# A change to a kernel

A Trainium2 kernel in raw Bass. Each change is traced through the code before it is run; then its result is given, and at the end why.

## The inputs

From the reference program:

~~~python
D_MODEL = 1024
BATCH = 1
SEQ = 512
DEPTH = 1
DEC_BATCH = 1
DEC_SEQ = 32
PAST_LEN = 256
CHUNK = 64
POOL_WIDTH = 512
POOL_GROUPS = 4
POOL_GROUP_DIM = POOL_WIDTH // POOL_GROUPS
POOL_WINDOWS = (2, 4, 8, 16)
POOL_STATE = max(POOL_WINDOWS) - 1
SB_HEADS = 8
SB_HEAD_DIM = 64
SB_WIDTH = SB_HEADS * SB_HEAD_DIM
Q_BLOCK = 128
D_FF = 4 * D_MODEL
PLE_DIM = 256
IN_WIDTH = POOL_WIDTH + 3 * SB_WIDTH + 2 * D_MODEL
EPS = 1e-6
kernel_name = "stickbreak_pool_hybrid_step"
_drawn_inputs = setup_inputs
def setup_inputs(seed: int = 0) -> dict:
    key = jax.random.key(seed)
    ks = jax.random.split(key, 24)
    f32 = jnp.float32
    def nrm(k, shape, scale):
        return jax.random.normal(k, shape, f32) * scale
    return {
        "x_prompt": nrm(ks[0], (BATCH, SEQ, D_MODEL), 1.0),
        "x_sample": nrm(ks[1], (DEC_BATCH, DEC_SEQ, D_MODEL), 1.0),
        "cache_k": nrm(ks[2], (DEPTH, DEC_BATCH, PAST_LEN, SB_HEADS, SB_HEAD_DIM), 1.0),
        "cache_v": nrm(ks[3], (DEPTH, DEC_BATCH, PAST_LEN, SB_HEADS, SB_HEAD_DIM), 1.0),
        "state_pool": nrm(ks[4], (DEPTH, DEC_BATCH, POOL_STATE, POOL_WIDTH), 1.0),
        "p_prompt": nrm(ks[5], (DEPTH, BATCH, SEQ, PLE_DIM), 1.0),
        "p_sample": nrm(ks[6], (DEPTH, DEC_BATCH, DEC_SEQ, PLE_DIM), 1.0),
        "g_mix": 1.0 + nrm(ks[7], (DEPTH, D_MODEL), 0.05),
        "w_in": nrm(ks[8], (DEPTH, D_MODEL, IN_WIDTH), D_MODEL ** -0.5),
        "b_gate": nrm(ks[9], (DEPTH, 2 * D_MODEL), 0.1),
        "w_pool_grp": nrm(ks[10], (DEPTH, POOL_GROUPS, POOL_GROUP_DIM, POOL_GROUP_DIM), POOL_GROUP_DIM ** -0.5),
        "pool_scale": 1.0 + nrm(ks[11], (DEPTH, POOL_WIDTH), 0.1),
        "w_pool_up": nrm(ks[12], (DEPTH, POOL_WIDTH, D_MODEL), POOL_WIDTH ** -0.5),
        "w_sb_up": nrm(ks[13], (DEPTH, SB_WIDTH, D_MODEL), SB_WIDTH ** -0.5),
        "w_out": nrm(ks[14], (DEPTH, D_MODEL, D_MODEL), D_MODEL ** -0.5),
        "g_mlp": 1.0 + nrm(ks[15], (DEPTH, D_MODEL), 0.05),
        "w_up": nrm(ks[16], (DEPTH, D_MODEL, D_FF), D_MODEL ** -0.5),
        "w_down": nrm(ks[17], (DEPTH, D_FF, D_MODEL), D_FF ** -0.5),
        "g_ple": 1.0 + nrm(ks[18], (DEPTH, D_MODEL), 0.05),
        "w_ple_gate": nrm(ks[19], (DEPTH, D_MODEL, D_MODEL), D_MODEL ** -0.5),
        "w_ple_proj": nrm(ks[20], (DEPTH, PLE_DIM, D_MODEL), PLE_DIM ** -0.5),
        "g_final": 1.0 + nrm(ks[21], (D_MODEL,), 0.05),
    }
def setup_inputs(seed=0):
    import zlib
    import numpy as np
    out = dict(_drawn_inputs(seed))
    spreads = {}
    factors = {'b_gate': 2.691, 'g_ple': 23.213}
    for name, (base, spread) in spreads.items():
        noise = np.random.default_rng([zlib.crc32(name.encode()), seed]).standard_normal(out[name].shape)
        drawn = base * np.exp(spread * noise) if base else spread * noise
        out[name] = __import__('jax').numpy.asarray(drawn.astype(out[name].dtype))
    for name, factor in factors.items():
        out[name] = (out[name] * factor).astype(out[name].dtype)
    return out
~~~

## The kernel

This version passes the check below. Parts that the changes do not touch are left out, as marked.

~~~python
from contextlib import ExitStack
import numpy as np
import concourse.bass as bass
from concourse import mybir
ALU = mybir.AluOpType
ACT = mybir.ActivationFunctionType
F32 = mybir.dt.float32
F32R = mybir.dt.float32r
P = 128
D_MODEL = 1024
SEQ = 512
DEC = 32
PAST = 256
TOK = SEQ + DEC
HALF = TOK // 2
HEADS = 8
DH = 64
PAIRS = HEADS * DH // P
GROUPS = 4
WINDOWS = (2, 4, 8, 16)
STATE = max(WINDOWS) - 1
D_FF = 4 * D_MODEL
PLE = 256
EPS = 1e-6
# ... lines 25 to 30 stand in the diff
CHUNKS = D_FF // D_MODEL
MLP_PER = 2 * KT
T_PLE = T_MLP + CHUNKS * MLP_PER
N_TILES = T_PLE + KT
W_RING = 4
# ... lines 36 to 44 stand in the diff
N_STAT2 = N_MLP + CHUNKS * MLP_PER + 1
N_PLE = N_STAT2
# ... lines 47 to 55 left out
PADW = STATE + SEQ + STATE + DEC
U_PROMPT = STATE
U_STATE = STATE + SEQ
U_SAMPLE = U_STATE + STATE
LOG_EXP = "natural_log_exp_and_others"
SIGMOID = "sigmoid_and_others"
# ... lines 62 to 84 left out
def hybrid_step_kernel(nc, w_tiles, x_t, p_t, ck_t, cv, state_t, w_grp, w_ple, vecs,
                       y_t, k_t, v_t, pool_t):
    ctx = ExitStack()
    with ctx:
        def sb(name, shape, dt=F32):
            return ctx.enter_context(nc.sbuf_tensor(name, shape, dt))
        def sem(name):
            return ctx.enter_context(nc.semaphore(name))
        raw = sb("raw", [P, RAW_RING, D_MODEL])
        w_hi = sb("w_hi", [P, W_RING, KT, P], F32R)
        w_lo = sb("w_lo", [P, W_RING, KT, P], F32R)
        a_hi = sb("a_hi", [P, KT * TOK], F32R)
        a_lo = sb("a_lo", [P, KT * TOK], F32R)
        b_hi = sb("b_hi", [P, KT * TOK], F32R)
        b_lo = sb("b_lo", [P, KT * TOK], F32R)
        xt = sb("xt", [P, KT, TOK])
        gates = sb("gates", [P, 2 * KT, TOK])
        rn = sb("rn", [P, TOK])
        ev = sb("ev", [P, 3, 576])
        upad = sb("upad", [P, GROUPS, PADW])
        ysb = sb("ysb", [P, PAIRS, TOK])
        work = sb("work", [P, Z_COLS])
        ckt = sb("ckt", [P, PAIRS, PAST])
        cvn = sb("cvn", [P, PAST // P, HEADS * DH])
        qbd = sb("qbd", [P, PAIRS, 2 * DEC])
        kst = sb("kst", [P, PAIRS, DEC])
        vst = sb("vst", [P, PAIRS, DEC])
        ident = sb("ident", [P, P])
        negtri = sb("negtri", [P, P], F32R)
# ... lines 114 to 120 stand in the diff
            vec[:, 4 * KT:6 * KT], vec[:, 6 * KT:6 * KT + GROUPS])
        def halves(ap):
            return ap.rearrange("p (a c) -> p a c", a=2)
        def cols(buf, k, lo=0, hi=TOK):
            return buf[:, k * TOK + lo:k * TOK + hi]
        def result(n):
            s = result_slot(n)
            return psum[:, 2 * s:2 * s + 2, 0:HALF]
        def pair_result(j, i):
            return result(j if isinstance(i, int) and i == 0 else S1_PER + j)
# ... lines 131 to 134 left out
        zs2_ps = psum[0:DEC, 5, 0:ZS]
        os_ps = psum[:, 6, 0:ZS]
# ... lines 137 to 144 stand in the diff
        acc = work[:, 0:TOK]
        var = work[:, TOK:2 * TOK]
        p_raw = gates[:, 0:2, :]
        wp_raw = gates[:, 2:6, 0:SEQ]
        pr_of, wp_of = 0, 2 * TOK
        taken = sem("taken")
        x_in = [sem(f"x_in{k}") for k in range(KT)]
        vec_in = sem("vec_in")
        grp_in = sem("grp_in")
# ... lines 154 to 159 stand in the diff
        full = sem("full")
        const_made = sem("const_made")
# ... lines 162 to 167 stand in the diff
        var_done = sem("var_done")
        log_done = sem("log_done")
# ... lines 170 to 191 left out
        mean_done = sem("mean_done")
        mhi_done = sem("mhi_done")
        mlo_done = sem("mlo_done")
# ... lines 195 to 198 left out
        sig_done = sem("sig_done")
# ... lines 200 to 208 left out
        psig_done = sem("psig_done")
        fin_done = sem("fin_done")
# ... lines 211 to 222 stand in the diff
                    sp.dma_start(raw[:, s, :], w_tiles[r * RAW_RING + s, :, :]).then_inc(raw_in[s], 16)
            for k in range(KT):
                sp.wait_ge(fin_done, k + 1)
                sp.dma_start(y_t[k, :, :], xt[:, k, :]).then_inc(out_done, 16)
            sp.wait_ge(out_done, 16 * KT)
        @block.gpsimd
        def _(pool):
# ... lines 230 to 232 left out
            for n in range(STATE + 1):
                pool.memset(invc[:, n:n + 1], 1.0 / (n + 1)).then_inc(const_made, 1)
            pool.memset(qbd[:, :, :], 0.0).then_inc(const_made, 1)
            pool.memset(upad[:, :, 0:STATE], 0.0).then_inc(const_made, 1)
            pool.wait_ge(base_made, 3)
            pool.affine_select(out=ident[:, :], in_=ident[:, :], compare_op=ALU.not_equal, fill=1.0,
                               base=0, pattern=[[-1, P]], channel_multiplier=1).then_inc(const_made, 1)
# ... lines 240 to 245 stand in the diff
                    pool.affine_select(out=d, in_=d, compare_op=ALU.is_gt, fill=0.0,
                                       base=0, pattern=[[1, P]], channel_multiplier=-1).then_inc(done, 1)
# ... lines 248 to 274 stand in the diff
            def input_hi(k, g):
                act.activation(cols(a_hi, k), xt[:, k, :], ACT.Copy, scale=g[:, k:k + 1]).then_inc(xhi_done, 1)
            def square(k, n0):
                if k >= 2:
                    act.wait_ge(sq_added, n0 + k - 1)
                act.activation(ev[:, 1 + k % 2, 0:TOK], xt[:, k, :], ACT.Square).then_inc(sq_done, 1)
            def root(nth):
                act.activation(ev[:, 1, 0:TOK], var, ACT.Ln).then_inc(log_done, 1)
                act.wait_ge(log_done, nth)
# ... lines 284 to 299 stand in the diff
            act.wait_ge(var_done, 1)
            root(1)
# ... lines 302 to 309 left out
            def stick_hi(hh, i):
                g = 2 * i + hh
                act.wait_ge(spm_done, g * QB + QB)
                act.activation(b_hi[:, SOF:SOF + Z_COLS], work[:, :], ACT.Copy).then_inc(shi_done, 1)
            def prob(hh, i):
                g = 2 * i + hh
                act.wait_ge(c_done, g + 1)
                act.activation(work[:, :], z_ps, ACT.Exp).then_inc(prob_done, 1)
            def prob_hi(hh, i):
                g = 2 * i + hh
                act.wait_ge(pm_done, g * QB + QB)
# ... lines 321 to 341 stand in the diff
                act.wait_ge(taken, 3 + i * S1_PER)
                act.dma_start(v_t[i, :, :], ev[:, 2, 0:TOK]).then_inc(kv_out[1], 16)
# ... lines 344 to 390 stand in the diff
            act.activation(work_s2, zs2_ps, ACT.Abs).then_inc(act_own, 1)
            act.wait_ge(act_own, 2 * HEADS + 2)
            act.activation(work_s, work_s, ACT.Exp, scale=-1.0).then_inc(act_own, 1)
            act.activation(work_s2, work_s2, ACT.Exp, scale=-1.0).then_inc(act_own, 1)
# ... lines 395 to 413 stand in the diff
                act.wait_ge(mix_done, m + 1)
                act.activation(cols(b_hi, m), gates[:, m, :], ACT.Copy).then_inc(bhi_done, 1)
            tables(LOG_EXP)
# ... lines 417 to 419 left out
            for m in range(KT):
                split(T_OUT + m + AHEAD)
                act.wait_ge(taken, N_OUT + m + 1)
# ... lines 423 to 465 left out
            for s in kv_out:
                act.wait_ge(s, 16 * PAIRS)
        @block.tensor
        def _(pe):
            def product(out, hi, lo, rhi, rlo, first, last, check=True):
                pe.matmul(out, hi, rhi, start=first, stop=False, skip_group_check=True)
                pe.matmul(out, hi, rlo, start=False, stop=False, skip_group_check=True)
                return pe.matmul(out, lo, rhi, start=False, stop=last, skip_group_check=True)
            def take(n, i=0, per=0):
# ... lines 475 to 484 stand in the diff
                                  start=(q == 0), stop=False, skip_group_check=True)
                    for h in range(2):
                        pe.matmul(base[:, h, :], w_hi[:, s, wk, :], cols(lo, k, h * HALF, (h + 1) * HALF),
                                  start=False, stop=False, skip_group_check=True)
                    for h in range(2):
                        mm = pe.matmul(base[:, h, :], w_lo[:, s, wk, :],
                                       cols(hi, k, h * HALF, (h + 1) * HALF),
                                       start=False, stop=(q == len(ks) - 1), skip_group_check=True)
                return mm
            def weights(t, i=0, per=0):
                pe.wait_ge(wlo_done, t + 1 + i * per)
# ... lines 496 to 505 stand in the diff
                    mm = pe.matmul(out[:, h, :], negone[:, :].bitcast(F32), acc[:, h * HALF:(h + 1) * HALF],
# ... lines 507 to 518 left out
            def sums(hh, i):
                g = 2 * i + hh
                pe.wait_ge(slo_done, g + 1)
                for b in range(QB):
                    for c in range(b, QB):
                        lhs = negtri if c == b else negone
                        z = z_ps[:, Z_OFF[b] + P * (c - b):Z_OFF[b] + Z_LEN[b]]
                        for part in (b_hi, b_lo):
                            mm = pe.matmul(z, lhs[:, :], part[:, SOF + Z_OFF[c]:SOF + Z_OFF[c] + Z_LEN[c]],
                                           start=False, stop=(c == QB - 1), skip_group_check=True)
                mm.then_inc(c_done, 1)
            def outputs(hh, i):
                g = 2 * i + hh
                pe.wait_ge(plo_done, g + 1)
                if hh == 0:
                    pe.wait_ge(vlo_done, i + 1)
                else:
                    pe.wait_ge(y_done, g)
                for b in range(QB):
                    vs = slice(VOF + P * b, VOF + P * (b + 1))
                    ps = slice(SOF + Z_OFF[b], SOF + Z_OFF[b] + Z_LEN[b])
                    mm = product(o_ps[:, P * b:SEQ], b_hi[:, vs], b_lo[:, vs], b_hi[:, ps], b_lo[:, ps],
                                 b == 0, b == QB - 1)
                mm.then_inc(o_done, 1)
# ... lines 543 to 549 left out
            def group(g):
# ... lines 551 to 554 left out
                pe.wait_ge(mlo_done, g + 1)
                wg = slice(GOF + g * P, GOF + (g + 1) * P)
                hi, lo = mean_part(0, g), mean_part(1, g)
# ... lines 558 to 560 left out
                mm.then_inc(full, 1)
            def pool_part(m):
# ... lines 563 to 601 stand in the diff
            pair(PAIRS - 1)
            for g in range(GROUPS):
# ... lines 604 to 609 stand in the diff
                for p in range(PAIRS):
                    pe.matmul(zs_ps[:, b * ZS + p * 2 * DEC:b * ZS + (p + 1) * 2 * DEC],
# ... lines 612 to 617 left out
            take(N_VS)
# ... lines 619 to 626 stand in the diff
                z = zs_ps[:, b * ZS:(b + 1) * ZS]
                pe.matmul(z, tri, work[:, b * ZS:(b + 1) * ZS], start=False, stop=False, skip_group_check=True)
                if b == 0:
                    pe.matmul(z, one, work[:, ZS:2 * ZS], start=False, stop=False, skip_group_check=True)
# ... lines 631 to 638 stand in the diff
                o = os_ps[:, p * 2 * DEC:(p + 1) * 2 * DEC]
                q = slice(p * 2 * DEC, (p + 1) * 2 * DEC)
                for b in range(2):
                    pe.matmul(o, cvn[:, b, P * p:P * (p + 1)], work[:, b * ZS:(b + 1) * ZS][:, q],
                              start=(b == 0), stop=False, skip_group_check=True)
# ... lines 644 to 650 stand in the diff
                weights(t)
# ... lines 652 to 654 left out
                dense(result(n), t % W_RING, [(k, m % 2 * 4 + k) for k in range(4)], A).then_inc(full, 1)
# ... lines 656 to 661 left out
            def mlp(c, j):
# ... lines 663 to 668 left out
                ready = None
                if isinstance(c, int) and c == 0 and j == 0:
                    ready = lambda k: (xlo_done, KT + k + 1)
                if j == KT:
                    ready = lambda k: (hlo_done, c * KT + (k + 1))
# ... lines 674 to 707 left out
        def _(dve):
            own = [0]
            def link(ins):
                own[0] += 1
                ins.then_inc(dve_own, 1)
                dve.wait_ge(dve_own, own[0])
            def split(t, i=0, per=0):
                s = t % W_RING
                dve.wait_ge(whi_done, t + 1 + i * per)
                dve.tensor_tensor(w_lo[:, s, :, :].rearrange("p k c -> p (k c)"), raw[:, t % RAW_RING, :],
                                  w_hi[:, s, :, :].rearrange("p k c -> p (k c)"), ALU.subtract).then_inc(wlo_done, 1)
            def input_lo(k, g, n0):
                dve.wait_ge(xhi_done, n0 + k + 1)
# ... lines 721 to 727 stand in the diff
                else:
                    dve.wait_ge(sq_added, n0 + k)
                    dve.tensor_tensor(acc, acc, e, ALU.add).then_inc(sq_added, 1)
            def embeddings_lo():
                dve.wait_ge(pt_done, 2)
                dve.tensor_tensor(b_lo[:, pr_of:pr_of + 2 * TOK].rearrange("p (k t) -> p k t", k=2), p_raw,
                                  b_hi[:, pr_of:pr_of + 2 * TOK].rearrange("p (k t) -> p k t", k=2),
                                  ALU.subtract).then_inc(ptlo_done, 1)
                dve.tensor_tensor(b_lo[:, wp_of:wp_of + 4 * SEQ].rearrange("p (k t) -> p k t", k=4), wp_raw,
                                  b_hi[:, wp_of:wp_of + 4 * SEQ].rearrange("p (k t) -> p k t", k=4),
                                  ALU.subtract).then_inc(ptlo_done, 1)
            def inverse_rms(sums, nth, signal):
                dve.tensor_scalar(halves(var), sums, -1.0 / D_MODEL, EPS, ALU.mult, ALU.add).then_inc(signal, 1)
# ... lines 741 to 743 left out
                link(dve.tensor_tensor(t, t, var, ALU.mult))
                link(dve.scalar_tensor_tensor(out=rn[:, :], in0=t, scalar=1.5, in1=r, op0=ALU.add, op1=ALU.mult))
# ... lines 746 to 760 stand in the diff
            split(3)
            dve.wait_ge(stat0, 1)
            inverse_rms(psum[:, 6:8, 0:HALF], 1, var_done)
            def stick(hh, i):
                g = 2 * i + hh
                dve.wait_ge(ln_done, g + 1)
                dve.scalar_tensor_tensor(out=work[:, :], in0=z_ps, scalar=0.0, in1=work[:, :],
                                         op0=ALU.max, op1=ALU.add).then_inc(sp_done, 1)
            def stick_lo(hh, i):
                dve.wait_ge(shi_done, 2 * i + hh + 1)
                dve.tensor_tensor(b_lo[:, SOF:SOF + Z_COLS], work[:, :], b_hi[:, SOF:SOF + Z_COLS],
                                  ALU.subtract).then_inc(slo_done, 1)
            def prob_lo(hh, i):
                dve.wait_ge(phi_done, 2 * i + hh + 1)
                dve.tensor_tensor(b_lo[:, SOF:SOF + Z_COLS], work[:, :], b_hi[:, SOF:SOF + Z_COLS],
                                  ALU.subtract).then_inc(plo_done, 1)
            def head_out(hh, i):
                r = slice(DH * hh, DH * hh + DH)
                dve.wait_ge(o_done, 2 * i + hh + 1)
                dve.tensor_copy(ysb[r, i, 0:SEQ], o_ps[r, :]).then_inc(y_done, 1)
            def gate(jj, i):
                j = 4 + jj
# ... lines 783 to 808 stand in the diff
                dve.scalar_tensor_tensor(out=halves(cols(a_lo, PAIRS + g)), in0=result(N_GRP + g),
                                         scalar=pscale[:, g:g + 1], in1=halves(cols(a_hi, PAIRS + g)),
                                         op0=ALU.mult, op1=ALU.subtract).then_inc(taken, 1)
            def pair(i):
                first = isinstance(i, int) and i == 0
                last = isinstance(i, int) and i == PAIRS - 1
# ... lines 815 to 821 stand in the diff
                dve.wait_ge(taken, 1 + i * S1_PER)
                for h in range(2):
                    r = slice(DH * h, DH * (h + 1))
                    dve.tensor_copy(qbd[r, i, DEC * h:DEC * (h + 1)], q[r, SEQ:TOK])
# ... lines 826 to 833 stand in the diff
                normed(1, k, i, S1_PER, pair_result(1, i)).then_inc(taken, 1)
                dve.wait_ge(taken, 2 + i * S1_PER)
                dve.tensor_copy(kst[:, i, :], k[:, SEQ:TOK])
                dve.wait_ge(qkhi_done, 2 * i + 2)
                dve.tensor_tensor(b_lo[:, KOF:KOF + TOK], k, b_hi[:, KOF:KOF + TOK], ALU.subtract)\
# ... lines 839 to 849 stand in the diff
                u = upad[:, i, :]
                dve.tensor_tensor(u[:, U_PROMPT:U_PROMPT + HALF], pair_result(3, i)[:, 0, :], rn[:, 0:HALF], ALU.mult)
                dve.tensor_tensor(u[:, U_PROMPT + HALF:U_STATE], pair_result(3, i)[:, 1, 0:SEQ - HALF],
                                  rn[:, HALF:SEQ], ALU.mult)
                dve.tensor_tensor(u[:, U_SAMPLE:PADW], pair_result(3, i)[:, 1, SEQ - HALF:HALF],
                                  rn[:, SEQ:TOK], ALU.mult).then_inc(taken, 1)
# ... lines 856 to 862 left out
                split(AHEAD + 4, i, S1_PER)
# ... lines 864 to 894 stand in the diff
            pair(PAIRS - 1)
            ah = a_hi[:, 0:PAIRS * TOK].rearrange("p (k t) -> p k t", k=PAIRS)
            al = a_lo[:, 0:PAIRS * TOK].rearrange("p (k t) -> p k t", k=PAIRS)
            def heads_lo(nth, c):
                dve.wait_ge(ybhi_done, nth)
                dve.tensor_tensor(al[:, :, c], ysb[:, :, c], ah[:, :, c], ALU.subtract).then_inc(yblo_done, 1)
            def gated(n, g, nth):
                dve.wait_ge(sig_done, nth)
                dve.wait_ge(full, n + 1)
                dve.tensor_tensor(halves(gates[:, g, :]), result(n), halves(gates[:, g, :]), ALU.mult)\
# ... lines 905 to 928 stand in the diff
                o = os_ps.rearrange("p (k q) -> p k q", k=PAIRS)
                dve.tensor_copy(ysb[r, :, SEQ:TOK], o[r, :, DEC * h:DEC * (h + 1)]).then_inc(y_done, 1)
# ... lines 931 to 937 stand in the diff
                gated(N_ATT + m, KT + m, KT + m + 1)
                dve.wait_ge(taken, N_ATT + m + 1)
# ... lines 940 to 944 left out
            def add_residual(n, m, i=0, per=0):
                dve.wait_ge(full, n + 1 + i * per)
# ... lines 947 to 1003 left out
def kernel(x_prompt, x_sample, cache_k, cache_v, state_pool, p_prompt, p_sample,
# ... lines 1005 to 1036 left out
        "w_tiles": np.stack(tiles),
# ... lines 1038 to 1048 left out
    ins = [nc.dram_tensor(n, a.shape, F32, kind="ExternalInput").ap() for n, a in arrays.items()]
# ... lines 1050 to 1059 left out
~~~

## The check

Each version is built for the chip and then run in the instruction-level simulator with its race detector on. The run must end, and the outputs must be finite and agree with the reference within bounds. A version can fail by a data race, a semaphore race, a deadlock, NaN or inf, wrong values, a read of memory that it has not written, or a refusal by the build. The simulator fills memory that was never written with NaN and refuses most reads of bytes that still belong to an earlier tile.

## Change 1, to the kernel above

~~~diff
--- before.py
+++ after.py
@@ -25,6 +25,7 @@
 KT = D_MODEL // P
 QB = SEQ // P
 S1_PER = 8
+POOL_SQUARES = KT // 2
 T_MIX = PAIRS * S1_PER
 T_OUT = T_MIX + KT
 T_MLP = T_OUT + KT
@@ -36,9 +37,9 @@
 RAW_RING = 2
 AHEAD = W_RING - 1
 N_GRP = T_MIX
-N_VS = N_GRP + GROUPS + 2
-N_POOL = [N_GRP + GROUPS + m + (m >= 2) for m in range(KT)]
-N_ATT = N_VS + KT - 1
+N_VS = N_GRP + GROUPS + KT // 2
+N_POOL = [N_GRP + GROUPS + m + (m >= KT // 2) for m in range(KT)]
+N_ATT = N_GRP + GROUPS + KT + 1
 N_OUT = N_ATT + KT
 N_STAT1 = N_OUT + KT + 1
 N_MLP = N_STAT1
@@ -114,7 +115,7 @@
         negone = sb("negone", [P, P], F32R)
         vec = sb("vec", [P, 4 * KT + 2 * KT + GROUPS])
         invc = sb("invc", [P, STATE + 1])
-        mean3 = [sb("mean3_hi", [P, TOK], F32R), sb("mean3_lo", [P, TOK], F32R)]
+        mean0 = [sb("mean0_hi", [P, TOK], F32R), sb("mean0_lo", [P, TOK], F32R)]
         psum = ctx.enter_context(nc.psum_tensor("psum", [P, 8, 512], F32))
         g_mix, g_mlp, g_ple, g_fin, bgate, pscale = (
             vec[:, 0:KT], vec[:, KT:2 * KT], vec[:, 2 * KT:3 * KT], vec[:, 3 * KT:4 * KT],
@@ -137,8 +138,10 @@
         QOF, KOF, VOF, SOF, GOF = 0, TOK, 2 * TOK, 2 * TOK + SEQ, KT * TOK - GROUPS * P
         MOF = SOF + Z_COLS
         assert MOF + TOK <= GOF
+        gates_flat = gates[:, :, :].rearrange("p k t -> p (k t)")
+        window = [gates_flat[:, 2 * KT * TOK - n * PADW:][:, 0:PADW] for n in (1, 2)]
         def mean_part(part, g):
-            return mean3[part][:, :] if g == 3 else (b_hi, b_lo)[part][:, (MOF, QOF, KOF)[g]:][:, 0:TOK]
+            return mean0[part][:, :] if g == 0 else (b_hi, b_lo)[part][:, (QOF, KOF, MOF)[g - 1]:][:, 0:TOK]
         work_s = work[:, 0:2 * ZS]
         work_s2 = work[0:DEC, 2 * ZS:3 * ZS]
         vsn = work[0:DEC, 3 * ZS:3 * ZS + HEADS * DH]
@@ -154,6 +157,9 @@
         past_in = sem("past_in")
         state_in = sem("state_in")
         ple_in = sem("ple_in")
+        half_in = [sem("half_in0"), sem("half_in1")]
+        half_hi_done = sem("half_hi_done")
+        half_lo_done = sem("half_lo_done")
         raw_in = [sem(f"raw_in{s}") for s in range(RAW_RING)]
         whi_done = sem("whi_done")
         wlo_done = sem("wlo_done")
@@ -162,6 +168,7 @@
         base_made = sem("base_made")
         xhi_done = sem("xhi_done")
         xlo_done = sem("xlo_done")
+        pool_own = sem("pool_own")
         sq_done = sem("sq_done")
         sq_added = sem("sq_added")
         stat0 = sem("stat0")
@@ -211,12 +218,19 @@
         out_done = sem("out_done")
         pool_out = sem("pool_out")
         block = ctx.enter_context(nc.Block())
+        N_CONST = STATE + 1 + 5
         @block.sync
         def _(sp):
-            for k in range(KT):
-                sp.dma_start(xt[:, k, :], x_t[k, :, :]).then_inc(x_in[k], 16)
-                if k < RAW_RING:
-                    sp.dma_start(raw[:, k, :], w_tiles[k, :, :]).then_inc(raw_in[k], 16)
+            first = (("w", 0), ("x", 0), ("x", 1), ("w", 1), ("x", 2), ("x", 3), ("x", 4), ("w", 2), ("x", 5),
+                     ("x", 6), ("x", 7))
+            for what, n in first:
+                if what == "x":
+                    sp.dma_start(xt[:, n, :], x_t[n, :, :]).then_inc(x_in[n], 16)
+                elif n < 2:
+                    part = slice(n * D_MODEL // 2, (n + 1) * D_MODEL // 2)
+                    sp.dma_start(raw[:, 0, part], w_tiles[0, :, part]).then_inc(half_in[n], 16)
+                else:
+                    sp.dma_start(raw[:, 1, :], w_tiles[1, :, :]).then_inc(raw_in[1], 16)
             with sp.Fori(1, N_TILES // RAW_RING) as r:
                 for s in range(RAW_RING):
                     sp.wait_ge(wlo_done, r * RAW_RING + (s - RAW_RING + 1))
@@ -240,6 +254,44 @@
             pool.affine_select(out=negtri[:, :], in_=work[:, 0:P], compare_op=ALU.is_ge, fill=0.0,
                                base=0, pattern=[[-1, P]], channel_multiplier=1).then_inc(const_made, 1)
             pool.tensor_copy(negone[:, :], work[:, P:2 * P]).then_inc(const_made, 1)
+            pool_own_count = [0]
+            def link(ins):
+                pool_own_count[0] += 1
+                ins.then_inc(pool_own, 1)
+                pool.wait_ge(pool_own, pool_own_count[0])
+            pool.wait_ge(const_made, N_CONST)
+            for k in range(POOL_SQUARES):
+                x, e = xt[:, k, :], ev[:, 1 + k % 2, 0:TOK]
+                pool.wait_ge(x_in[k], 16)
+                if k == 0:
+                    pool.tensor_tensor(acc, x, x, ALU.mult).then_inc(sq_added, 1)
+                else:
+                    link(pool.tensor_tensor(e, x, x, ALU.mult))
+                    pool.wait_ge(sq_added, k)
+                    pool.tensor_tensor(acc, acc, e, ALU.add).then_inc(sq_added, 1)
+            def window_sums(g):
+                pool.wait_ge(taken, 4 + g * S1_PER)
+                if g == 0:
+                    pool.wait_ge(state_in, 16)
+                u = upad[:, g, :]
+                pool.dma_start(pool_t[0, :, g, :], u[:, U_STATE - STATE:U_STATE]).then_inc(pool_out, 16)
+                pool.dma_start(pool_t[1, :, g, :], u[:, PADW - STATE:PADW]).then_inc(pool_out, 16)
+                src, lo, reach = u, 0, 1
+                for level in range(WINDOWS[g].bit_length() - 1):
+                    dst = window[level % 2]
+                    link(pool.tensor_tensor(dst[:, lo + reach:PADW], src[:, lo + reach:PADW],
+                                            src[:, lo:PADW - reach], ALU.add))
+                    src, lo, reach = dst, lo + reach, 2 * reach
+                return src
+            def window_mean(g, src):
+                w, u = WINDOWS[g], upad[:, g, :]
+                early = src[:, U_PROMPT:U_PROMPT + w]
+                full_sum, mean = src[:, U_PROMPT + w:PADW], src[:, U_PROMPT:PADW]
+                pool.tensor_scalar(full_sum, full_sum, 1.0 / w, None, ALU.mult)
+                link(pool.tensor_tensor(early, early, invc[:, 0:w], ALU.mult))
+                pool.wait_ge(pool_out, 32 * (g + 1))
+                pool.tensor_tensor(u[:, U_PROMPT:PADW], mean, u[:, U_PROMPT:PADW], ALU.subtract)\
+                    .then_inc(mean_done, 1)
             def mask_diagonals(done):
                 for b in range(QB):
                     d = work[:, Z_OFF[b]:Z_OFF[b] + P]
@@ -248,27 +300,28 @@
             for g in range(HEADS):
                 pool.wait_ge(sp_done, g + 1)
                 mask_diagonals(spm_done)
+                if g % 2 == 0:
+                    sums = window_sums(g // 2)
+                if g == HEADS - 2:
+                    window_mean(g // 2, sums)
                 pool.wait_ge(prob_done, g + 1)
                 mask_diagonals(pm_done)
+                if g % 2 == 0 and g != HEADS - 2:
+                    window_mean(g // 2, sums)
             new = work_s2.rearrange("p (h q) -> p h q", h=HEADS)
             for ready, done in ((sp_done, spm_done), (prob_done, pm_done)):
                 pool.wait_ge(ready, HEADS + 1)
                 pool.affine_select(out=new, in_=new, compare_op=ALU.is_gt, fill=0.0,
                                    base=0, pattern=[[0, HEADS], [1, DEC]], channel_multiplier=-1).then_inc(done, 1)
-        N_CONST = STATE + 1 + 5
         @block.scalar
         def _(act):
             act.dma_start(vec[:, :], vecs).then_inc(vec_in, 16)
-            act.dma_start(ev[:, 0, 0:GROUPS * P], w_grp).then_inc(grp_in, 16)
-            act.dma_start(ckt[:, :, :], ck_t).then_inc(past_in, 16)
-            act.dma_start(cvn[:, :, :], cv).then_inc(past_in, 16)
-            act.dma_start(upad[:, :, U_STATE:U_SAMPLE], state_t).then_inc(state_in, 16)
             def split(t, i=0, per=0, left=None):
                 if left is None:
                     left = results_by(t - W_RING)
                 s = t % W_RING
-                act.wait_ge(raw_in[t % RAW_RING], 16 * (t // RAW_RING + 1) + i * (16 * per // RAW_RING))
-                if left:
+                act.wait_ge(raw_in[t % RAW_RING], 16 * (t // RAW_RING + t % RAW_RING) + i * (16 * per // RAW_RING))
+                if left is not None:
                     act.wait_ge(full, left + i * per)
                 act.activation(w_hi[:, s, :, :].rearrange("p k c -> p (k c)"), raw[:, t % RAW_RING, :],
                                ACT.Copy).then_inc(whi_done, 1)
@@ -284,16 +337,27 @@
                 act.activation(ev[:, 1, 0:TOK], ev[:, 1, 0:TOK], ACT.Exp, scale=-0.5).then_inc(root_done, 1)
             def tables(name):
                 act.preload_act_table_set(name)
+            def half(n, done):
+                part = slice(n * D_MODEL // 2, (n + 1) * D_MODEL // 2)
+                act.wait_ge(half_in[n], 16)
+                act.activation(w_hi[:, 0, :, :].rearrange("p k c -> p (k c)")[:, part], raw[:, 0, part],
+                               ACT.Copy).then_inc(done, 1)
             tables(LOG_EXP)
-            split(0)
+            half(0, half_hi_done)
             act.wait_ge(vec_in, 16)
             for k in range(KT):
                 act.wait_ge(x_in[k], 16)
                 input_hi(k, g_mix)
-                if k in (3, 7):
-                    split(1 if k == 3 else 2)
-            for k in range(KT):
+                if k == 1:
+                    half(1, whi_done)
+                if k == 4:
+                    split(1)
+            act.dma_start(ev[:, 0, 0:GROUPS * P], w_grp).then_inc(grp_in, 16)
+            act.dma_start(upad[:, :, U_STATE:U_SAMPLE], state_t).then_inc(state_in, 16)
+            for k in range(POOL_SQUARES, KT):
                 square(k, 0)
+                if k == POOL_SQUARES + 1:
+                    split(2)
             act.wait_ge(grp_in, 16)
             act.activation(b_hi[:, GOF:GOF + GROUPS * P], ev[:, 0, 0:GROUPS * P], ACT.Copy).then_inc(ghi_done, 1)
             split(3)
@@ -321,21 +385,28 @@
                 act.activation(b_hi[:, SOF:SOF + Z_COLS], work[:, :], ACT.Copy).then_inc(phi_done, 1)
             def mean_hi(g):
                 act.wait_ge(mean_done, g + 1)
-                act.activation(mean_part(0, g), ev[:, 2, 0:TOK], ACT.Copy).then_inc(mhi_done, 1)
+                out = mean_part(0, g)
+                act.activation(out[:, 0:SEQ], upad[:, g, U_PROMPT:U_STATE], ACT.Copy)
+                act.activation(out[:, SEQ:TOK], upad[:, g, U_SAMPLE:PADW], ACT.Copy).then_inc(mhi_done, 1)
+            def sigmoid(m):
+                act.activation(gates[:, m, :], gates[:, m, :], ACT.Sigmoid,
+                               bias=bgate[:, m:m + 1]).then_inc(sig_done, 1)
             def pair(i):
                 first = isinstance(i, int) and i == 0
                 last = isinstance(i, int) and i == PAIRS - 1
                 if not first:
-                    prob(1, i - 1)
                     split(AHEAD + 0, i, S1_PER, 0)
-                    prob_hi(1, i - 1)
                 act.wait_ge(taken, 1 + i * S1_PER)
                 act.activation(b_hi[:, QOF:QOF + TOK], ev[:, 0, 0:TOK], ACT.Copy).then_inc(qkhi_done, 1)
                 split(AHEAD + 1, i, S1_PER, 1)
                 act.wait_ge(taken, 2 + i * S1_PER)
                 act.activation(b_hi[:, KOF:KOF + TOK], ev[:, 1, 0:TOK], ACT.Copy).then_inc(qkhi_done, 1)
                 act.dma_start(k_t[i, :, :], ev[:, 1, 0:TOK]).then_inc(kv_out[0], 16)
+                if not first:
+                    prob(1, i - 1)
                 split(AHEAD + 2, i, S1_PER, 2)
+                if not first:
+                    prob_hi(1, i - 1)
                 chain(0, i)
                 split(AHEAD + 3, i, S1_PER, 3)
                 stick_hi(0, i)
@@ -344,47 +415,44 @@
                 act.wait_ge(vt_done, i + 1)
                 act.activation(b_hi[:, VOF:VOF + SEQ], o_ps, ACT.Copy).then_inc(vhi_done, 1)
                 split(AHEAD + 4, i, S1_PER, 4)
+                if last:
+                    tables(SIGMOID)
+                    for m in range(KT):
+                        sigmoid(m)
+                    tables(LOG_EXP)
+                    mean_hi(0)
+                split(AHEAD + 5, i, S1_PER, 5)
                 prob(0, i)
-                split(AHEAD + 5, i, S1_PER, 5)
+                split(AHEAD + 6, i, S1_PER, 6)
                 prob_hi(0, i)
-                if last:
-                    mean_hi(0)
                 chain(1, i)
-                split(AHEAD + 6, i, S1_PER, 6)
+                split(AHEAD + 7, i, S1_PER, 7)
                 if last:
                     mean_hi(1)
                 stick_hi(1, i)
                 if last:
                     mean_hi(2)
-                split(AHEAD + 7, i, S1_PER, 7)
-                if last:
                     mean_hi(3)
             pair(0)
+            act.dma_start(ckt[:, :, :], ck_t).then_inc(past_in, 16)
+            act.dma_start(cvn[:, :, :], cv).then_inc(past_in, 16)
             with act.Fori(1, PAIRS - 1) as i:
                 pair(i)
             pair(PAIRS - 1)
-            act.dma_start(pool_t[0, :, :, :], upad[:, :, U_STATE - STATE:U_STATE]).then_inc(pool_out, 16)
-            act.dma_start(pool_t[1, :, :, :], upad[:, :, PADW - STATE:PADW]).then_inc(pool_out, 16)
             def group_hi(g):
                 act.wait_ge(full, N_GRP + g + 1)
                 act.activation(halves(cols(a_hi, PAIRS + g)), result(N_GRP + g), ACT.Copy,
                                scale=pscale[:, g:g + 1]).then_inc(ghi_done, 1)
-            def sigmoid(m):
-                act.activation(gates[:, m, :], gates[:, m, :], ACT.Sigmoid,
-                               bias=bgate[:, m:m + 1]).then_inc(sig_done, 1)
-            prob(1, PAIRS - 1)
             for g in range(GROUPS):
                 group_hi(g)
+            split(T_MIX + AHEAD)
+            split(T_MIX + 1 + AHEAD)
+            prob(1, PAIRS - 1)
             prob_hi(1, PAIRS - 1)
-            split(T_MIX + AHEAD)
-            tables(SIGMOID)
-            act.wait_ge(taken, T_MIX)
-            for m in range(4):
-                sigmoid(m)
+            split(T_MIX + 2 + AHEAD)
             act.wait_ge(y_done, HEADS)
             av = a_hi[:, 0:PAIRS * TOK].rearrange("p (k t) -> p k t", k=PAIRS)
             act.activation(av[:, :, 0:SEQ], ysb[:, :, 0:SEQ], ACT.Copy).then_inc(ybhi_done, 1)
-            tables(LOG_EXP)
             act.wait_ge(z_done, HEADS + 1)
             act.wait_ge(plo_done, HEADS)
             act.activation(work_s, zs_ps, ACT.Abs).then_inc(act_own, 1)
@@ -395,19 +463,16 @@
             act.wait_ge(act_own, 2 * HEADS + 4)
             act.activation(work_s, work_s, ACT.Ln, bias=1.0).then_inc(act_own, 1)
             act.activation(work_s2, work_s2, ACT.Ln, bias=1.0).then_inc(ln_done, 1)
-            split(T_MIX + 1 + AHEAD)
+            split(T_MIX + 3 + AHEAD)
             act.wait_ge(c_done, HEADS + 1)
             act.activation(work_s, zs_ps, ACT.Exp).then_inc(act_own, 1)
             act.activation(work_s2, zs2_ps, ACT.Exp).then_inc(prob_done, 1)
             tables(SIGMOID)
-            for m in range(4, KT + 2):
-                sigmoid(m)
-            split(T_MIX + 2 + AHEAD)
             act.wait_ge(y_done, HEADS + 2)
             act.activation(av[:, :, SEQ:TOK], ysb[:, :, SEQ:TOK], ACT.Copy).then_inc(ybhi_done, 1)
-            for m in range(2, KT):
+            act.wait_ge(taken, T_MIX)
+            for m in range(KT):
                 sigmoid(KT + m)
-            split(T_MIX + 3 + AHEAD)
             for m in range(KT):
                 if m % 2 == 0:
                     split(T_MIX + KT // 2 + m // 2 + AHEAD)
@@ -475,10 +540,12 @@
                 before = result_before(n) if isinstance(i, int) and i == 0 else n - 2
                 if before is not None:
                     pe.wait_ge(taken, taken_by(before) + i * per)
-            def dense(base, s, ks, acts, ready=None):
+            def dense(base, s, ks, acts, ready=None, weights_ready=None):
                 for q, (k, wk) in enumerate(ks):
                     if ready is not None:
                         pe.wait_ge(*ready(k))
+                    if weights_ready is not None and k % (KT // 2) == 0:
+                        pe.wait_ge(*weights_ready(k))
                     hi, lo = acts
                     for h in range(2):
                         pe.matmul(base[:, h, :], w_hi[:, s, wk, :], cols(hi, k, h * HALF, (h + 1) * HALF),
@@ -496,10 +563,10 @@
             ALL = [(k, k) for k in range(KT)]
             A = (a_hi, a_lo)
             B = (b_hi, b_lo)
-            def tile(j, i, ready=None):
+            def tile(j, i):
                 weights(j, i, S1_PER)
                 take(j, i, S1_PER)
-                dense(pair_result(j, i), j % W_RING, ALL, A, ready).then_inc(full, 1)
+                dense(pair_result(j, i), j % W_RING, ALL, A).then_inc(full, 1)
             def stats(n):
                 out = psum[:, 6:8, 0:HALF] if n is None else result(n)
                 for h in range(2):
@@ -563,39 +630,40 @@
                 t, n = T_MIX + m // 2, N_POOL[m]
                 weights(t)
                 take(n)
-                if m == 0:
-                    pe.wait_ge(taken, N_GRP + GROUPS)
-                dense(result(n), t % W_RING, [(PAIRS + k, m % 2 * 4 + k) for k in range(4)], A).then_inc(full, 1)
+                dense(result(n), t % W_RING, [(PAIRS + k, m % 2 * 4 + k) for k in range(4)], A,
+                      (lambda k: (taken, N_GRP + 1 + k - PAIRS)) if m == 0 else None).then_inc(full, 1)
             def pair(i):
                 first = isinstance(i, int) and i == 0
-                tile(0, i, (lambda k: (xlo_done, k + 1)) if first else None)
-                if not first:
-                    outputs(1, i - 1)
+                if first:
+                    dense(result(0), 0, ALL, A, lambda k: (xlo_done, k + 1),
+                          lambda k: (half_lo_done, 1) if k < KT // 2 else (wlo_done, 1)).then_inc(full, 1)
+                else:
+                    tile(0, i)
                 tile(1, i)
                 if first:
                     pe.wait_ge(const_made, N_CONST)
                     pe.wait_ge(sq_added, KT)
                     stats(None).then_inc(stat0, 1)
+                else:
+                    sums(1, i - 1)
                 tile(2, i)
                 if first:
                     pe.wait_ge(var_done, 1)
                     tile(3, i)
                     pe.wait_ge(taken, 4)
+                else:
+                    outputs(1, i - 1)
                 scores(0, i)
                 if not first:
                     tile(3, i)
                 v_rows(i)
                 tile(4, i)
-                if first:
-                    tile(5, i)
+                tile(5, i)
                 sums(0, i)
-                tile(6 if first else 5, i)
+                tile(6, i)
                 outputs(0, i)
                 scores(1, i)
-                if not first:
-                    tile(6, i)
                 tile(7, i)
-                sums(1, i)
             pair(0)
             with pe.Fori(1, PAIRS - 1) as i:
                 pair(i)
@@ -604,6 +672,9 @@
                 group(g)
             pool_part(0)
             pool_part(1)
+            sums(1, PAIRS - 1)
+            pool_part(2)
+            pool_part(3)
             outputs(1, PAIRS - 1)
             pe.wait_ge(past_in, 32)
             for b in range(2):
@@ -619,8 +690,8 @@
             for p in range(PAIRS):
                 mm = pe.transpose(psum[0:DEC, 2 * result_slot(N_VS), P * p:P * (p + 1)], vst[:, p, :], ident[:, :])
             mm.then_inc(full, 1)
-            pool_part(2)
-            pool_part(3)
+            pool_part(4)
+            pool_part(5)
             pe.wait_ge(spm_done, HEADS * QB + 1)
             tri, one = negtri[:, :].bitcast(F32), negone[:, :].bitcast(F32)
             for b in range(2):
@@ -631,8 +702,7 @@
                 pe.matmul(z, one[0:DEC, :], work_s2, start=False, stop=True, skip_group_check=True)
             pe.matmul(zs2_ps, tri[0:DEC, 0:DEC], work_s2, start=False, stop=True,
                       skip_group_check=True).then_inc(c_done, 1)
-            pool_part(4)
-            pool_part(5)
+            pool_part(6)
             pe.wait_ge(pm_done, HEADS * QB + 1)
             pe.wait_ge(taken, N_VS + 1)
             for p in range(PAIRS):
@@ -644,7 +714,6 @@
                 mm = pe.matmul(o, vsn[:, P * p:P * (p + 1)], work_s2[:, q], start=False, stop=True,
                                skip_group_check=True)
             mm.then_inc(o_done, 1)
-            pool_part(6)
             pool_part(7)
             for m in range(KT):
                 t, n = T_MIX + KT // 2 + m // 2, N_ATT + m
@@ -721,7 +790,7 @@
                 dve.scalar_tensor_tensor(out=cols(a_lo, k), in0=xt[:, k, :], scalar=g[:, k:k + 1],
                                          in1=cols(a_hi, k), op0=ALU.mult, op1=ALU.subtract).then_inc(xlo_done, 1)
             def add_square(k, n0):
-                dve.wait_ge(sq_done, n0 + k + 1)
+                dve.wait_ge(sq_done, n0 - POOL_SQUARES + k + 1)
                 e = ev[:, 1 + k % 2, 0:TOK]
                 if k == 0:
                     dve.tensor_copy(acc, e).then_inc(sq_added, 1)
@@ -746,15 +815,24 @@
             def normed(n, out, i=0, per=0, banks=None):
                 dve.wait_ge(full, n + 1 + i * per)
                 return dve.tensor_tensor(halves(out), result(n) if banks is None else banks, halves(rn[:, :]), ALU.mult)
-            split(0)
+            def half(n, hi_done, done):
+                part = slice(n * D_MODEL // 2, (n + 1) * D_MODEL // 2)
+                dve.wait_ge(hi_done, 1)
+                dve.tensor_tensor(w_lo[:, 0, :, :].rearrange("p k c -> p (k c)")[:, part], raw[:, 0, part],
+                                  w_hi[:, 0, :, :].rearrange("p k c -> p (k c)")[:, part],
+                                  ALU.subtract).then_inc(done, 1)
+            half(0, half_hi_done, half_lo_done)
             dve.wait_ge(vec_in, 16)
             for k in range(KT):
                 input_lo(k, g_mix, 0)
-                if k in (3, 7):
-                    split(1 if k == 3 else 2)
-            dve.wait_ge(const_made, N_CONST)
-            for k in range(KT):
+                if k == 1:
+                    half(1, whi_done, wlo_done)
+                if k == 4:
+                    split(1)
+            for k in range(POOL_SQUARES, KT):
                 add_square(k, 0)
+                if k == POOL_SQUARES + 1:
+                    split(2)
             dve.wait_ge(ghi_done, 1)
             dve.tensor_tensor(b_lo[:, GOF:GOF + GROUPS * P], ev[:, 0, 0:GROUPS * P],
                               b_hi[:, GOF:GOF + GROUPS * P], ALU.subtract).then_inc(glo_done, 1)
@@ -783,26 +861,11 @@
                 dve.wait_ge(full, j + 1 + i * S1_PER)
                 dve.tensor_tensor(halves(gates[:, 4 * i + jj, :]), pair_result(j, i), halves(rn[:, :]), ALU.mult)\
                    .then_inc(taken, 1)
-            def window_mean(g):
-                w, u = WINDOWS[g], upad[:, g, :]
-                src, lo, reach = u, 0, 1
-                for level in range(w.bit_length() - 1):
-                    dst = ev[:, level % 2, :]
-                    link(dve.tensor_tensor(dst[:, lo + reach:PADW], src[:, lo + reach:PADW],
-                                           src[:, lo:PADW - reach], ALU.add))
-                    src, lo, reach = dst, lo + reach, 2 * reach
-                early = src[:, U_PROMPT:U_PROMPT + w]
-                link(dve.scalar_tensor_tensor(out=early, in0=early, scalar=float(w), in1=invc[:, 0:w],
-                                              op0=ALU.mult, op1=ALU.mult))
-                if g > 0:
-                    dve.wait_ge(mlo_done, g)
-                for a, n, d in ((U_PROMPT, SEQ, 0), (U_SAMPLE, DEC, SEQ)):
-                    ins = dve.scalar_tensor_tensor(out=ev[:, 2, d:d + n], in0=src[:, a:a + n], scalar=1.0 / w,
-                                                   in1=u[:, a:a + n], op0=ALU.mult, op1=ALU.subtract)
-                ins.then_inc(mean_done, 1)
             def mean_lo(g):
                 dve.wait_ge(mhi_done, g + 1)
-                dve.tensor_tensor(mean_part(1, g), ev[:, 2, 0:TOK], mean_part(0, g), ALU.subtract)\
+                hi, lo = mean_part(0, g), mean_part(1, g)
+                dve.tensor_tensor(lo[:, 0:SEQ], upad[:, g, U_PROMPT:U_STATE], hi[:, 0:SEQ], ALU.subtract)
+                dve.tensor_tensor(lo[:, SEQ:TOK], upad[:, g, U_SAMPLE:PADW], hi[:, SEQ:TOK], ALU.subtract)\
                    .then_inc(mlo_done, 1)
             def group_lo(g):
                 dve.wait_ge(ghi_done, g + 2)
@@ -815,7 +878,6 @@
                 q, k, v = (ev[:, n, 0:TOK] for n in range(3))
                 if not first:
                     split(AHEAD + 0, i, S1_PER)
-                    prob_lo(1, i - 1)
                 dve.wait_ge(full, 1 + i * S1_PER)
                 dve.scalar_tensor_tensor(out=halves(q), in0=pair_result(0, i), scalar=DH ** -0.5, in1=halves(rn[:, :]),
                                          op0=ALU.mult, op1=ALU.mult).then_inc(taken, 1)
@@ -826,8 +888,6 @@
                 dve.wait_ge(qkhi_done, 2 * i + 1)
                 dve.tensor_tensor(b_lo[:, QOF:QOF + TOK], q, b_hi[:, QOF:QOF + TOK], ALU.subtract)\
                    .then_inc(qklo_done, 1)
-                if not first:
-                    head_out(1, i - 1)
                 split(AHEAD + 1, i, S1_PER)
                 if not first:
                     dve.wait_ge(kv_out[0], 16 * i)
@@ -839,11 +899,14 @@
                    .then_inc(qklo_done, 1)
                 split(AHEAD + 2, i, S1_PER)
                 if not first:
+                    prob_lo(1, i - 1)
+                if not first:
                     dve.wait_ge(kv_out[1], 16 * i)
                 normed(2, v, i, S1_PER, pair_result(2, i)).then_inc(taken, 1)
                 dve.wait_ge(taken, 3 + i * S1_PER)
                 dve.tensor_copy(vst[:, i, :], v[:, SEQ:TOK])
                 if not first:
+                    head_out(1, i - 1)
                     stick(0, i)
                     split(AHEAD + 3, i, S1_PER)
                 dve.wait_ge(full, 4 + i * S1_PER)
@@ -864,31 +927,25 @@
                 gate(0, i)
                 split(AHEAD + 5, i, S1_PER)
                 if last:
+                    dve.wait_ge(mean_done, GROUPS)
+                gate(1, i)
+                split(AHEAD + 6, i, S1_PER)
+                if last:
+                    mean_lo(0)
+                prob_lo(0, i)
+                gate(2, i)
+                head_out(0, i)
+                split(AHEAD + 7, i, S1_PER)
+                stick(1, i)
+                if last:
+                    mean_lo(1)
+                stick_lo(1, i)
+                gate(3, i)
+                if last:
+                    mean_lo(2)
+                    mean_lo(3)
                     for s in kv_out:
                         dve.wait_ge(s, 16 * PAIRS)
-                    dve.wait_ge(state_in, 16)
-                    window_mean(0)
-                prob_lo(0, i)
-                if last:
-                    mean_lo(0)
-                gate(1, i)
-                head_out(0, i)
-                split(AHEAD + 6, i, S1_PER)
-                stick(1, i)
-                if last:
-                    window_mean(1)
-                    mean_lo(1)
-                gate(2, i)
-                if last:
-                    window_mean(2)
-                stick_lo(1, i)
-                if last:
-                    mean_lo(2)
-                split(AHEAD + 7, i, S1_PER)
-                if last:
-                    window_mean(3)
-                    mean_lo(3)
-                gate(3, i)
             pair(0)
             with dve.Fori(1, PAIRS - 1) as i:
                 pair(i)
@@ -905,24 +962,25 @@
                    .then_inc(taken, 1)
             for g in range(GROUPS):
                 group_lo(g)
-            prob_lo(1, PAIRS - 1)
             split(T_MIX + AHEAD)
             gated(N_POOL[0], 0, 1)
             gated(N_POOL[1], 1, 2)
+            split(T_MIX + 1 + AHEAD)
+            prob_lo(1, PAIRS - 1)
+            gated(N_POOL[2], 2, 3)
+            gated(N_POOL[3], 3, 4)
+            split(T_MIX + 2 + AHEAD)
             head_out(1, PAIRS - 1)
+            heads_lo(1, slice(0, SEQ))
             dve.wait_ge(full, N_VS + 1)
             dve.tensor_copy(vsn, psum[0:DEC, 2 * result_slot(N_VS), :]).then_inc(taken, 1)
-            heads_lo(1, slice(0, SEQ))
             dve.wait_ge(ln_done, HEADS + 1)
             dve.scalar_tensor_tensor(out=work_s, in0=zs_ps, scalar=0.0, in1=work_s, op0=ALU.max, op1=ALU.add)
             dve.scalar_tensor_tensor(out=work_s2, in0=zs2_ps, scalar=0.0, in1=work_s2,
                                      op0=ALU.max, op1=ALU.add).then_inc(sp_done, 1)
-            gated(N_POOL[2], 2, 3)
-            gated(N_POOL[3], 3, 4)
-            split(T_MIX + 1 + AHEAD)
             gated(N_POOL[4], 4, 5)
             gated(N_POOL[5], 5, 6)
-            split(T_MIX + 2 + AHEAD)
+            split(T_MIX + 3 + AHEAD)
             dve.wait_ge(o_done, HEADS + 1)
             for h in range(2):
                 r = slice(DH * h, DH * (h + 1))
@@ -931,7 +989,6 @@
             heads_lo(2, slice(SEQ, TOK))
             gated(N_POOL[6], 6, 7)
             gated(N_POOL[7], 7, 8)
-            split(T_MIX + 3 + AHEAD)
             for m in range(KT):
                 if m % 2 == 0:
                     split(T_MIX + KT // 2 + m // 2 + AHEAD)
~~~

### Trace

1. Hunks in order.
- Constants: `POOL_SQUARES = 4`, and new `N_VS`, `N_POOL`, `N_ATT`.
- Buffers: `mean3` becomes `mean0`; `window` is a view of `gates`; `mean_part` is remapped.
- Semaphores: `half_in`, `half_hi_done`, `half_lo_done` and `pool_own` are added.
- SP: tile 0 is loaded as two halves.
- Pool: squares 0 to 3, the window sums and means, and the `pool_t` DMAs move here.
- ACT: halves, the `split` count, `left is not None`, reordered pair and tail, sigmoids 0 to 7 in the last pair.
- PE: `weights_ready`, reordered `pair`, `pool_part` moved.
- DVE: halves, the `add_square` offset, no window code, reordered pair and tail.

2. Result numbers. N_GRP = 32. N_VS = 32+4+4 = 40. N_POOL = 36,37,38,39,41,42,43,44. N_ATT = 45, as before (38+7). PE issues groups 32-35, pool 0-3, VS, pool 4-7, so VS is number 40. DVE takes groups, pool 0-3, then `vsn`, then 4-7, the same order. `result_slot`, `result_before`, `taken_by` and `results_by` are left out; the diff leaves them unchanged.

3. Does the new raw count match the loads? Tile 0 increments only `half_in`. `raw_in[0]` gets 16 from tile 2; `split(2)` waits 16*(1+0) = 16. `raw_in[1]` gets 16 from tile 1 and 32 from tile 3; `split(1)` waits 16*(0+1), `split(3)` waits 16*(1+1) = 32. In the loops 16*8/2 = 64 per pair is four loads per slot. The SP refill with r=1, s=0 waits `wlo_done` 1, which DVE's second half gives after the first. Counts agree.

4. Tile 0 on PE. The halves are columns 0:512 and 512:1024, that is k 0-3 and 4-7. `dense` waits `half_lo_done` at k=0 and `wlo_done` 1 at k=4, plus `xlo_done` k+1. DVE's half waits on the matching `half_hi_done` or `whi_done`, so the high part exists. The skipped `take` concerns result 0, which has no predecessor. Closed.

5. `left`: `split(AHEAD + 0, i, S1_PER, 0)` now waits `full` 8i. Tile 8i+3 overwrites slot 3, last read by tile 8i-1, whose completion makes 8i. PE reaches it without needing tile 8i+3. The added wait is satisfiable and it protects the slot now that `prob` no longer precedes it.

6. Squares. Pool waits `const_made` 21: 16 reciprocals, `qbd`, `upad`, `ident`, `negtri`, `negone`. So `work` is free before `acc` is written. k=0 gives `sq_added` 1; k=1,2,3 write `ev` slots 2,1,2 with `link`, and reach 4. Slot 2 at k=3 follows the `sq_added` 2 wait made at k=2. ACT's `square(4)` waits 3 (Pool's slot-1 read done), `square(5)` waits 4. `add_square(4)` waits `sq_done` 1 and `sq_added` 4; at k=7 `sq_done` is 4. A later norm with n0=8, k=0 waits 8-4+1 = 5, right. The removed DVE `const_made` wait is implied by `sq_added` 4.

7. Do the window buffers collide with gates? `gates` has 16*544 = 8704 columns; PADW = 574. The buffers are 8130:8704 and 7556:8130, touching gates 13, 14, 15. The first gate writes there are `gate(1..3, 3)`. `gate(0, 3)` writes gate 12, ending at 7072. DVE has `dve.wait_ge(mean_done, GROUPS)` before `gate(1, i)` in the last pair. Sigmoids 0 to 7 end at column 4352. Closed by that wait.

8. Window arithmetic. Levels 1 to 4 leave lo = w-1 ≤ 15 = U_PROMPT, so every column read was written. `upad` 0:15 is memset, state columns wait on `state_in`, the rest on `taken` 4+8g. Early columns are scaled by 1/(n+1), later ones by 1/w, then u is subtracted: the old result. `tensor_scalar` has no own increment, but the following `link` puts one on the next Pool instruction, on other columns, and waits for it before the subtraction, which covers the `tensor_scalar` too. The overwrite of `u` waits `pool_out` 32*(g+1), and the next group's DMAs are issued after that wait, so the shared count is unambiguous. Reuse of `window[0]` in the next group follows spm and sp handshakes made after the subtraction.

9. Mean parts. g=0 is `mean0`; g=1 is QOF, g=2 KOF, g=3 MOF = 2880 to 3424, below GOF 3840. `mean_hi(1)` follows `chain(1, i)`, which acts on the scores that read Q and K; its lines are left out, but it takes |z| from them. Both halves of `upad` are read after `mean_done`, and nothing rewrites them later.

10. Pair order, middle i=1. PE: tiles 0, 1, `sums(1,0)`, tile 2, `outputs(1,0)`, `scores(0,1)`. ACT: split, Q, split, K, `prob(1,0)` on `c_done` 2, split on `full` 10, `prob_hi`. DVE: `prob_lo(1,0)` before `normed(2)`, then `head_out(1,0)`, then `stick(0,1)`. `outputs` waits `plo_done` 2, so `scores` overwrites z after Exp has read it. Tile 1 needs `taken` 8 from `gate(3,0)`, which DVE issues after `stick_lo(1,0)`; nothing there needs pair 1. Tile 7 needs `gate(1)`, issued before `prob_lo(0)`. `head_out(0)` follows `gate(2)`, whose tile 6 precedes `outputs(0)` on PE. No cycle.

11. Last pair and Pool. `mean_done` 4 needs `sp_done` 7 and `taken` 28, both earlier on DVE than its wait; `window_mean(3)` comes before Pool's `prob_done` 7 wait, so no loop. `mean_lo(0)` waits ACT's `mean_hi(0)`, placed before `prob(0)`. `mean_hi(1)` is before `stick_hi(1)` and `mean_lo(1)` before `stick_lo(1)`: consistent.

12. Tail. ACT: `group_hi`, tiles 35, 36 (`full` 38), `prob(1,3)`, `prob_hi`, tile 37 (`full` 40). PE: pool 0, 1, `sums`, pool 2, 3, `outputs`. DVE: gates 0, 1, tile 36, `prob_lo`, gates 2, 3, tile 37, `head_out`. Pool part 2 needs `taken` 37 and `wlo_done` 34. Pool part 5 needs VS taken (41), which needs `ybhi_done` 1, which needs `y_done` 8. Tile 38 waits `full` 43, after pool 5 and before `c_done` 9 is wanted. Pool 6 needs gate 4, pool 7 gate 5, both before DVE's `o_done` 9 wait. All advance. `pool_part(0)` waits `taken` 33 to 36 per k, one per `group_lo`.

13. Tables and sigmoid counts. Sigmoids 0-7 sit between SIGMOID and LOG_EXP loads; 8-15 come after the later SIGMOID load. `sig_done` m+1 matches each `gated`. The moved `ckt`, `cvn` loads are still awaited by `past_in` 32; `w_grp` by `grp_in`.

14. Legality: Pool touches only SBUF here; no PSUM operand appears in the added lines. SBUF does not grow.

15. No fault is found. The riskiest access is Pool's scratch in `gates`, closed by `dve.wait_ge(mean_done, GROUPS)`. The remaining doubt is in the left-out slot functions and the waits of `v_rows` and `chain`. The forecast is that the version passes.

Verdict before the run: it passes the check (chance of passing: 80 in 100).

### Result

The version passed the check.

## Why change 1 passed

A near version failed with a semaphore race:

~~~text
SemaphoreRace: Activation (I-294) waits for semaphore $114 half_in >= 16, which can be met by SP (I-52) (incremented it to 16) and also by SP (I-55) (incremented it to 32): on hardware the wait may pass after either.
~~~

From that version to this one:

~~~diff
--- before.py
+++ after.py
@@ -158,5 +158,5 @@
         state_in = sem("state_in")
         ple_in = sem("ple_in")
-        half_in = sem("half_in")
+        half_in = [sem("half_in0"), sem("half_in1")]
         half_hi_done = sem("half_hi_done")
         half_lo_done = sem("half_lo_done")
@@ -229,5 +229,5 @@
                 elif n < 2:
                     part = slice(n * D_MODEL // 2, (n + 1) * D_MODEL // 2)
-                    sp.dma_start(raw[:, 0, part], w_tiles[0, :, part]).then_inc(half_in, 16)
+                    sp.dma_start(raw[:, 0, part], w_tiles[0, :, part]).then_inc(half_in[n], 16)
                 else:
                     sp.dma_start(raw[:, 1, :], w_tiles[1, :, :]).then_inc(raw_in[1], 16)
@@ -322,5 +322,5 @@
                 s = t % W_RING
                 act.wait_ge(raw_in[t % RAW_RING], 16 * (t // RAW_RING + t % RAW_RING) + i * (16 * per // RAW_RING))
-                if left:
+                if left is not None:
                     act.wait_ge(full, left + i * per)
                 act.activation(w_hi[:, s, :, :].rearrange("p k c -> p (k c)"), raw[:, t % RAW_RING, :],
@@ -340,5 +340,5 @@
             def half(n, done):
                 part = slice(n * D_MODEL // 2, (n + 1) * D_MODEL // 2)
-                act.wait_ge(half_in, 16 * (n + 1))
+                act.wait_ge(half_in[n], 16)
                 act.activation(w_hi[:, 0, :, :].rearrange("p k c -> p (k c)")[:, part], raw[:, 0, part],
                                ACT.Copy).then_inc(done, 1)
~~~

The place most easily broken is the load of weight tile 0 in two halves. SP issues two DMAs into `raw[:, 0, part]`, and ACT copies each half as soon as it has landed.

In the near version both DMAs incremented one `half_in`, and ACT waited `16 * (n + 1)`. The message names SP I-52 (to 16) and SP I-55 (to 32): the wait for 16 by I-294 can be met by either. The rule is in the message and on the Trainium skill's DMA page: a DMA's 16 is made of up to 16 engine completions that finish independently, so two DMAs in flight on one semaphore can fill the count before the first has fully landed. `half(0, half_hi_done)` could then have read stale columns of `raw`.

This version gives each DMA its own semaphore, `.then_inc(half_in[n], 16)`, and waits `act.wait_ge(half_in[n], 16)`. Each semaphore has one increment, so 16 can only mean that half has landed.

The later loads of slot 0 use `raw_in[0]`, which first rises with tile 2; the count `16 * (t // RAW_RING + t % RAW_RING)` gives 16 for tile 2, 16 for tile 1 and 32 for tile 3. The other differing line, `if left is not None:`, adds a wait only where `left` is 0; the message does not concern it.

The trace in hindsight. The forecast was right. Step 3 has the counts, "Tile 0 increments only `half_in`", and step 4 the chain through `half_lo_done` and `wlo_done`; neither says why `half_in` is a pair of semaphores, which is the real risk.

Step 13 holds with m read as the gate's number, 0 to 15: the sigmoids run in that order, and `gated` waits `m + 1` for the pool gates and `KT + m + 1`, 9 to 16, for the attention gates, one more than the gate's number in both.

Steps 2, 9 and 15 rest on left-out lines: the slot functions, `chain` and `v_rows`. The pass settles those doubts for the simulator. The chip is not run.

To carry over. When one DMA is split into several that are in flight together, check that each part that is waited for before the others have landed has its own semaphore; a wait for 16 on a shared one does not tell which part has landed.
